# A change to a kernel

A Trainium2 kernel in raw Bass. Each change is traced through the code before it is run; then its result is given, and at the end why.

## The inputs

From the reference program:

~~~python
D_MODEL = 1024
BATCH = 1
SEQ = 256
DEPTH = 1
SB_WIDTH = D_MODEL // 2
SB_HEAD_DIM = 64
SB_HEADS = SB_WIDTH // SB_HEAD_DIM
SB_BLOCK = 128
HGRN_WIDTH = D_MODEL // 2
HGRN_HEAD_DIM = 128
HGRN_HEADS = HGRN_WIDTH // HGRN_HEAD_DIM
HGRN_CHUNK = 64
N_EXPERTS = 32
TOP_K = 4
D_FF = D_MODEL
SWIGLU_ALPHA = 1.702
SWIGLU_LIMIT = 7.0
EXPERT_BLOCK = 128
DEEPNORM_ALPHA = (2 * DEPTH) ** 0.25
DEEPNORM_BETA = (8 * DEPTH) ** -0.25
LN_EPS = 1e-5
RMS_EPS = 1e-6
IN_SPLITS = (SB_WIDTH, SB_WIDTH, SB_WIDTH, HGRN_WIDTH, HGRN_WIDTH, HGRN_WIDTH, HGRN_WIDTH, D_MODEL, D_MODEL)
IN_WIDTH = sum(IN_SPLITS)
D_CONV = D_MODEL
CONV_A_WIDTH = 3
EXPAND = 2
D_INNER = EXPAND * D_MODEL
HEAD_DIM = 64
N_HEADS = D_INNER // HEAD_DIM
N_GROUPS = 4
D_STATE = 128
SSD_CONV_WIDTH = 4
CHUNK = 128
D_XBC = D_INNER + 2 * N_GROUPS * D_STATE
D_FF_2 = 2816
FFN_CONV_WIDTH = 3
N_IN = 2 * D_MODEL + 3 * D_CONV + D_INNER + D_XBC + N_HEADS
EPS = 1e-5
DT_MIN = 1e-3
DT_MAX = 1e-1
def setup_inputs(seed=0):
    out = dict(first_inputs(seed))
    for name, value in second_inputs(seed + 1).items():
        if name != "x":
            out[name + "_2"] = value
    return out
def setup_inputs(seed=0):
    import zlib
    import numpy as np
    out = dict(_drawn_inputs(seed))
    spreads = {}
    factors = {'hgrn_lb_logits': 8.0,
     'hgrn_norm_g': 4.742,
     'router_b': 4.801,
     'expert_b_up': 8.0,
     'expert_b_down': 8.0,
     'ssd_conv_b_2': 4.252,
     'd_skip_2': 8.0,
     'ssd_norm_w_2': 5.812,
     'norm_ffn_w_2': 4.445,
     'ffn_conv_b_2': 6.36,
     'final_norm_w_2': 2.781}
    for name, (base, spread) in spreads.items():
        noise = np.random.default_rng([zlib.crc32(name.encode()), seed]).standard_normal(out[name].shape)
        drawn = base * np.exp(spread * noise) if base else spread * noise
        out[name] = __import__('jax').numpy.asarray(drawn.astype(out[name].dtype))
    for name, factor in factors.items():
        out[name] = (out[name] * factor).astype(out[name].dtype)
    return out
~~~

## The kernel

This version passes the check below. Parts that the changes do not touch are left out, as marked.

~~~python
from collections import namedtuple
from contextlib import ExitStack
import numpy as np
import concourse.bass as bass
from concourse import mybir
from concourse.alu_op_type import AluOpType as ALU
FP32 = mybir.dt.float32
F32R = mybir.dt.float32r
INT32 = mybir.dt.int32
ACT = mybir.ActivationFunctionType
LOG_EXP = "natural_log_exp_and_others"
AX = mybir.AxisListType
P = 128
T = 256
TT = T // P
D = 1024
KD = D // P
COLS = 256
# ... lines 19 to 21 left out
N_EXPERTS, TOP_K, SLOTS = 32, 4, 64
EXPERT_UNITS, PLACES, ROUND = 6, 8, 4
EXTRA = {8: PLACES + 1, 9: PLACES, 10: PLACES + 2}
# ... lines 25 to 27 left out
PASSES = T // SLOTS
# ... lines 29 to 34 left out
def shape_constants():
    a, b = np.arange(P)[:, None], np.arange(P)[None, :]
    c = {
# ... lines 38 to 47 left out
        "mean128": np.full((P, P), 1.0 / 128),
# ... lines 49 to 56 left out
class Count:
    def __init__(self, eng, sem):
        self.eng, self.sem, self.n = eng, sem, 0
# ... lines 60 to 63 left out
    def wait(self, n=None):
        self.eng.wait_ge(self.sem, self.n if n is None else n)
class Stream:
    def __init__(self, s, sem, name, w_hi, w_lo):
        self.s, self.w_hi, self.w_lo = s, w_hi, w_lo
        self.full = s.raw_full[name]
# ... lines 70 to 72 left out
    def load(self, sp, q, s, src, kt, cols):
        n = 3 * q + s
        if not (isinstance(q, int) and q == 0):
            sp.wait_ge(self.lo_done, n - 2)
        dst = self.s.raw[:, s, 0:kt * cols].rearrange("p (k n) -> p k n", k=kt)
        sp.dma_start(dst, src).then_inc(self.full[s], 16)
    def hi(self, act, q, s, size, gemms=None):
        act.wait_ge(self.full[s], 16 * (q + 1))
        if gemms is not None:
# ... lines 82 to 87 left out
    def w(self, s, kt, cols):
        return (self.w_hi[:, s, 0:kt * cols].rearrange("p (k n) -> p k n", k=kt),
                self.w_lo[:, s, 0:kt * cols].rearrange("p (k n) -> p k n", k=kt))
class FrontStream:
    SLOTS = RING + 1
    def __init__(self, s, sem, w_hi, spare, spare_low):
        self.full, self.w_hi = s.raw_full["m1"], w_hi
# ... lines 95 to 101 left out
    def load(self, sp, n, src, kt, cols, gemms=None):
        if gemms is not None:
            sp.wait_ge(self.gemm_done, gemms)
        dst = self.raw(n)[:, 0:kt * cols].rearrange("p (k n) -> p k n", k=kt)
        sp.dma_start(dst, src).then_inc(self.full[n % self.SLOTS], 16)
    def hi(self, act, n, gemms=None):
        act.wait_ge(self.full[n % self.SLOTS], 16 * (n // self.SLOTS + 1))
        if gemms is not None:
# ... lines 110 to 114 left out
    def w(self, n, kt, cols):
        return (self.w_hi[:, n % RING, 0:kt * cols].rearrange("p (k n) -> p k n", k=kt),
                self.low(n)[:, 0:kt * cols].rearrange("p (k n) -> p k n", k=kt))
# ... lines 118 to 122 left out
def features_out(pe, bank, w, x, j, kt, first=True, last=True, wait_k=None):
    shared = not (first and last)
    for t in range(2):
        for k in range(kt):
            c = slice((2 * j + t) * P, (2 * j + t + 1) * P)
            if wait_k and t == 0:
                wait_k(k)
            m = product3(pe, bank[:, t * T:(t + 1) * T], (w[0][:, k, c], w[1][:, k, c]),
                         (x[0][:, k, :], x[1][:, k, :]), first and k == 0 and (t == 0 or not shared), last and k == kt - 1, shared)
    return m
def rows_out(pe, banks, w, kt, x_of, first, last, tile_done, unit_done, shared=False, wait_tile=None):
    for t in range(TT):
        c = slice(t * P, (t + 1) * P)
        if wait_tile:
            wait_tile(t)
        for k in range(kt):
            m = product3(pe, banks[t][:, :], (x_of(0, k)[:, c], x_of(1, k)[:, c]), (w[0][:, k, :], w[1][:, k, :]),
                         first and k == 0, last and k == kt - 1, shared)
        if last and t == 0:
            m.then_inc(tile_done, 1)
    m.then_inc(unit_done, 1)
class LayerNorm:
# ... lines 145 to 150 left out
    def centre(self, t, sources, centred=None):
        self.dve.wait_ge(self.var_ready, t + 1)
        n = D // len(sources)
        for c, x in enumerate(sources):
            ins = self.dve.scalar_tensor_tensor(out=self.h[:, t, n * c:n * c + n], in0=x, scalar=self.mv[:, t, 0:1],
                                                in1=self.g[:, n * c:n * c + n], op0=ALU.subtract, op1=ALU.mult)
            if centred is not None and c == len(sources) - 1:
# ... lines 158 to 160 left out
    def scale(self, t):
# ... lines 162 to 165 left out
def inverse_root(act, own, dst, tmp, src, scale, bias, signal):
    own.add(act.activation(tmp, src, ACT.Ln, scale=scale, bias=bias))
    own.wait()
    act.activation(dst, tmp, ACT.Exp, scale=-0.5).then_inc(signal, 1)
def mixer1(nc, A, s, out_dbg=None):
    with ExitStack() as ctx:
# ... lines 172 to 174 left out
        def sem(name):
            sems.append(nc.alloc_semaphore(name))
            return sems[-1]
# ... lines 178 to 269 left out
        def load_slot(sp, n, src, kt, cols):
            st.load(sp, n, src, kt, cols, gemms_after[n - st.SLOTS] if n >= st.SLOTS else None)
        def sync(sp):
            sp.dma_start(s.con[:, 0, :], A["constants"][:, 0:P]).then_inc(identity_loaded, 16)
            for t in range(TT):
                sp.dma_start(s.h[:, t, :], A["x"][0, t * P:t * P + P, :]).then_inc(x_loaded[t], 16)
            w_in = A["w_in"][0].rearrange("(k p) n -> p k n", p=P)
            for n, (seg, c) in enumerate(order):
# ... lines 278 to 282 left out
                if n == RING - 1:
                    rest = A["constants"][:, P:len(SHARED) * P].rearrange("p (n c) -> p n c", c=P)
                    sp.dma_start(s.con[:, 1:len(SHARED), :], rest).then_inc(con_loaded, 16)
                if n == RING + 1:
                    sp.dma_start(con1[:, :, :], A["constants"][:, len(SHARED) * P:].rearrange("p (n c) -> p n c", c=P)).then_inc(con1_loaded, 16)
                    sp.wait_ge(rows_zero, 1)
                    for name, (tile, r, rows) in s.row_map.items():
                        src = A[name]
# ... lines 291 to 295 left out
                        sp.dma_start(s.rows[r:r + rows, tile, :], src).then_inc(rows_loaded, 16)
                    sp.dma_start(s.dskip[0:16, :], A["d_skip_2"][0].rearrange("(j c) -> j c", c=2)).then_inc(small_loaded, 16)
                    sp.dma_start(rw[:, :, :], A["router_w"][0].rearrange("(k p) n -> p k n", p=P)).then_inc(small_loaded, 16)
                    sp.dma_start(rb[:, :], A["router_b"][0].partition_broadcast(P)).then_inc(small_loaded, 16)
                    b_up = A["expert_b_up"][0].rearrange("e (c n) -> (e c) n", n=512)
                    sp.dma_start(s.bias_rows[:, :], b_up).then_inc(bias_loaded, 16)
                    sp.dma_start(s.b_down[:, :], A["expert_b_down"][0]).then_inc(bias_loaded, 16)
# ... lines 303 to 306 left out
            for u, (name, c) in enumerate(branch_w):
                w = A[name][0].rearrange("(k p) n -> p k n", p=P)
# ... lines 309 to 312 left out
            def load_out(u):
                c, kh = u // 2, u % 2
                w = A["w_out"][0].rearrange("(k p) n -> p k n", p=P)
# ... lines 316 to 324 left out
            sp.dma_start(ln_g, A["ln1_g"][0].partition_broadcast(P)).then_inc(ln_loaded, 16)
            sp.dma_start(ln_b, A["ln1_b"][0].partition_broadcast(P)).then_inc(ln_loaded, 16)
# ... lines 327 to 338 left out
        def gpsimd(pool):
            pool.memset(s.rows[:, :, :], 0.0).then_inc(rows_zero, 1)
# ... lines 341 to 343 left out
        def scalar(act):
# ... lines 345 to 348 left out
            act.wait_ge(st.full[0], 16)
# ... lines 350 to 353 left out
            def evac(n, dst, func, scale=1.0):
                act.wait_ge(st.gemm_done, gemms_after[n])
                act.activation(dst, s.bank[n % 2][:, :], func, scale=scale).then_inc(evacuated[n % 2], 1)
# ... lines 357 to 365 left out
            def softplus_parts(g):
# ... lines 367 to 369 left out
                act.preload_act_table_set(LOG_EXP)
                own.add(act.activation(spl_flat, z_flat, ACT.Abs))
                own.wait()
                own.add(act.activation(spl_flat, spl_flat, ACT.Exp, scale=-1.0))
# ... lines 374 to 399 left out
            act.activation(s.cols[:, 0:3, :].rearrange("p a t -> p (a t)"), s.bank[6][:, 0:384], ACT.Copy).then_inc(cols_ready, 1)
# ... lines 401 to 409 left out
            for c in range(2):
                act.wait_ge(st.gemm_done, 9 + c)
                act.activation(pair(hq, c), s.bank[c][:, :], ACT.Tanh, scale=0.5).then_inc(q_tanh, 1)
# ... lines 413 to 433 left out
            act.preload_act_table_set(LOG_EXP)
# ... lines 435 to 438 left out
            act.activation(E, E, ACT.Exp, scale=-0.5).then_inc(rstd_ready, 1)
            split_hi(act, NW + 3)
            act.wait_ge(o_gated, 1)
            for h in range(4):
                act.activation(hg_hi[:, h, :], Q4[:, h, :], ACT.Copy, scale=half_g[:, h:h + 1]).then_inc(hg_hi_done, 1)
# ... lines 444 to 447 left out
            for c in range(4):
                act.wait_ge(hgr_out, c + 1)
                act.activation(pair(x_hi, c), pair(gates, c), ACT.Copy, scale=0.5).then_inc(merged_hi, 1)
# ... lines 451 to 454 left out
            act.preload_act_table_set(LOG_EXP)
# ... lines 456 to 465 left out
        def vector(dve):
# ... lines 467 to 476 left out
            for c in range(4):
                dve.wait_ge(tr_hi, c + 1)
                sl = slice(2 * c, 2 * c + 2)
# ... lines 480 to 498 left out
            def low(dst, bank, hi, ready, signal):
                dve.wait_ge(ready[0], ready[1])
                dve.tensor_tensor(dst, bank, hi.bitcast(FP32), ALU.subtract).then_inc(signal, 1)
# ... lines 502 to 507 left out
            dve.tensor_copy(s.rows[0:16, 0, :].rearrange("p (a c) -> p a c", a=2),
# ... lines 509 to 545 left out
            for h in range(4):
                for t in range(TT):
                    c = slice(t * P, (t + 1) * P)
# ... lines 549 to 556 left out
            def exponent_args(j):
                if j == 0:
                    last = hb[:, :, P - 1:P].to_broadcast([P, 4, P])
                    dve.tensor_tensor(E4[:, :, 0:P], last, hb[:, :, 0:P], ALU.subtract).then_inc(e_args, 1)
# ... lines 561 to 574 left out
            for j in range(10):
                n = 12 + j
                if j < 8:
# ... lines 578 to 586 left out
                    else:
                        h = HALVES[j - 1]
                        dve.tensor_tensor(Q[:, 0:512].rearrange("p (n h) -> p n h", h=h), halves(q_f, h)[1], halves(E, h)[1], ALU.mult).then_inc(qk_ready, 1)
                        for t in range(TT):
                            c = slice(t * P, (t + 1) * P)
# ... lines 592 to 667 left out
            def scaled_rows(t):
                dve.wait_ge(centred, t + 1)
                dve.wait_ge(ht_mm, 2 * t + 2)
                norm.scale(t)
# ... lines 672 to 726 left out
            step(dve.tensor_scalar(s.n_steps[0:1, 0:1], cnt[0:1, 15:16], float(N_EXPERTS), None, op0=ALU.add))
            step(dve.tensor_scalar(s.n_steps[0:1, 3:4], cnt[0:1, 15:16], float(N_EXPERTS - 1), None, op0=ALU.add))
            step(dve.tensor_scalar(s.n_steps[0:1, 4:5], cnt[0:1, 15:16], float(N_EXPERTS - ROUND), 1.0 / ROUND, op0=ALU.add, op1=ALU.mult))
            step(dve.tensor_scalar(s.n_steps[0:1, 5:6], cnt[0:1, 15:16], float(N_EXPERTS - 2 * ROUND), 1.0 / ROUND, op0=ALU.add, op1=ALU.mult))
            step(dve.tensor_scalar(s.n_steps[0:1, 2:3], cnt[0:1, 15:16], float(N_EXPERTS - 2 * ROUND), float(EXPERT_UNITS), op0=ALU.add, op1=ALU.mult))
            step(dve.tensor_scalar(s.n_steps[0:1, 1:2], cnt[0:1, 15:16], float(N_EXPERTS), 1.0 / ROUND, op0=ALU.add, op1=ALU.mult))
            dve.wait_ge(g_ready, 2)
            own.wait()
        def tensor(pe):
            def zero_products(n):
                for i in range(n):
                    pe.matmul(s.bank[7][:, 0:256], lhsT=s.rows[:, 0, :], rhs=s.rows[:, 1:3, :].rearrange("p n c -> p (n c)"), start=True, stop=True)
# ... lines 739 to 748 left out
            def gemm(n):
                st_w = st.w(n, KD, COLS)
                pe.wait_ge(st.lo_done, n + 1)
                seg, half = order[n]
                if seg in TOKEN_MAJOR:
                    rows_out(pe, s.bank[0:2], st.w(n, 4, 512), 4, lambda part, k: (x_hi, x_lo)[part][:, 4 * half + k, :],
                             half == 0, half == 1, token_first, st.gemm_done,
                             wait_tile=(lambda t: wait_bank(pe, n + t)) if half == 0 else None)
# ... lines 757 to 759 left out
            def z_products(g):
                pe.wait_ge(evacuated[0], 2)
                pe.wait_ge(evacuated[1], 2)
                for hh in range(4):
                    h = 4 * g + hh
                    r = slice(64 * (h % 2), 64 * (h % 2) + 64)
# ... lines 766 to 781 left out
            def pv(g):
# ... lines 783 to 787 left out
                for hh in range(4):
                    h = 4 * g + hh
                    r, c = slice(64 * (h % 2), 64 * (h % 2) + 64), T * (hh // 2)
# ... lines 791 to 795 left out
            def first_gemm():
                hi, lo = st.w(0, KD, COLS)
                for t in range(TT):
                    c, out = slice(t * P, t * P + P), s.bank[0][:, T * t:T * t + T]
                    for w, x in ((hi, x_hi), (hi, x_lo), (lo, x_hi)):
                        for k in range(KD):
                            if k == 0 and x is x_hi:
                                pe.wait_ge((first_lo, st.lo_done)[t] if w is lo else (first_hi, st.hi_done)[t], 1)
                            if t == 0 and w is hi and x is x_hi:
                                pe.wait_ge(tr_hi, k // 2 + 1)
                            if t == 0 and w is hi and x is x_lo:
                                pe.wait_ge(tr_free, k // 2 + 1)
                            m = pe.matmul(out, lhsT=w[:, k, c], rhs=x[:, k, :], start=(w is hi and x is x_hi and k == 0), stop=(w is lo and k == KD - 1))
# ... lines 809 to 818 left out
            for i in range(3):
                pe.transpose(s.bank[6][:, P * i:P * i + P], s.rows[:, i, :], C("identity")).then_inc(tr_done, 1)
# ... lines 821 to 838 left out
            def level(j):
# ... lines 840 to 849 left out
                else:
# ... lines 851 to 854 left out
                    for h in range(4):
                        out = slice(P * h, P * h + P)
# ... lines 857 to 962 left out
def experts(nc, A, s):
    UNITS = EXPERT_UNITS
    DVE_STEPS = 5 + 2 * 2
    with ExitStack() as ctx:
# ... lines 967 to 969 left out
        def sem(name):
            sems.append(nc.alloc_semaphore(name))
            return sems[-1]
        sb("late_units_place", [P, PLACES - 4, KD * 512])
        bias_t = s.bias_t
        places, full, load = s.expert_places, s.expert_full, s.load_expert_unit
        up_rows = s.raw[:, 2, 0:1024].rearrange("p (b n) -> p b n", b=2)
        y_rows, g_rows = s.raw[:, 2, 1024:1536], s.raw[:, 2, 1536:2048]
        xg = sb("x_gathered", [P, KD, SLOTS])
# ... lines 979 to 985 left out
        top = places[EXTRA[8]]
        ln_gb = top[:, 0:2 * D].rearrange("p (a d) -> p a d", a=2)
        stats = top[:, 2 * D:2 * D + 24].rearrange("p (t c s) -> p t c s", t=TT, c=2)
        mv = top[:, 2 * D + 24:2 * D + 32].rearrange("p (t c) -> p t c", t=TT)
        (unit_mm, first_mm, up_out, turned, bank_t_read, glu_ready, tanh_ready, act_ready, onehot_ready,
         gather_mm, gather_out, scatter_mm, scatter_out, y_out, scattered, bias_now_ready, dve_own) = (sem(n) for n in (
            "unit_mm", "first_mm", "up_out", "turned", "bank_t_read", "glu_ready", "tanh_ready", "act_ready", "onehot_ready",
            "gather_mm", "gather_out", "scatter_mm", "scatter_out", "y_out", "scattered", "bias_now_ready", "m2_dve_own"))
        ln_loaded, ln_own, act_own, var_ready, ln_rstd = (sem(n) for n in ("ln2_loaded", "ln_own", "m2_act_own", "m2_var_ready", "m2_ln_rstd"))
# ... lines 995 to 1000 stand in the diff
        ACC = 4
# ... lines 1002 to 1007 stand in the diff
            return eng.value_load(s.n_steps[0:1, 0:1], min_val=N_EXPERTS, max_val=PASSES * N_EXPERTS)
        def n_rounds(eng):
            return eng.value_load(s.n_steps[0:1, 1:2], min_val=N_EXPERTS // ROUND, max_val=PASSES * N_EXPERTS // ROUND)
        def last_step(eng):
            return eng.value_load(s.n_steps[0:1, 3:4], min_val=N_EXPERTS - 1, max_val=PASSES * N_EXPERTS - 1)
        def last_round(eng):
            return eng.value_load(s.n_steps[0:1, 4:5], min_val=N_EXPERTS // ROUND - 1, max_val=PASSES * N_EXPERTS // ROUND - 1)
        def early_round(eng):
            return eng.value_load(s.n_steps[0:1, 5:6], min_val=N_EXPERTS // ROUND - 2, max_val=PASSES * N_EXPERTS // ROUND - 2)
        def first_sync(sp):
            for j in range(PLACES, PLACES + ROUND * UNITS):
# ... lines 1019 to 1025 stand in the diff
                load(sp, PLACES + j, (q * ROUND + (ROUND + (PLACES + j) // UNITS)) % N_EXPERTS)
            with sp.Fori(0, rounds - 3) as q:
                for j in range(ROUND * UNITS):
                    reload(q, j)
            released = sp.value_load(s.n_steps[0:1, 2:3], min_val=(N_EXPERTS - 2 * ROUND) * UNITS, max_val=(PASSES * N_EXPERTS - 2 * ROUND) * UNITS)
# ... lines 1031 to 1044 stand in the diff
        def gpsimd(pool):
            pass
        def act_rows_copy(act, i):
            act.wait_ge(gather_mm, i)
            act.activation(g_rows[:, :], TB[0][:, :], ACT.Copy).then_inc(rows_out, 1)
        def act_gather_copy(act, i):
            act.wait_ge(gather_turned, i)
            act.activation(xg[:, :, :].rearrange("p (c q) n -> p q c n", c=2), TB[0][:, :].rearrange("p (q c n) -> p q c n", q=4, c=2),
                           ACT.Copy).then_inc(gather_out, 1)
        def act_step(act, i, last=False):
            act.wait_ge(first_mm, i + 1)
            act.activation(up_rows[:, 0, :], U[0][:, :], ACT.Copy).then_inc(up_out, 1)
            act.wait_ge(unit_mm, i * UNITS + 4)
            act.activation(up_rows[:, 1, :], U[1][:, :], ACT.Copy).then_inc(up_out, 1)
# ... lines 1059 to 1065 stand in the diff
                act.activation(s.gate_t[:, :], U[1][0:N_EXPERTS, 0:T], ACT.Copy).then_inc(gate_out, 1)
            act.wait_ge(scatter_mm, i + 1)
            act.activation(scatter[:, :], TB[1][:, 0:T], ACT.Copy).then_inc(scatter_out, 1)
# ... lines 1069 to 1075 stand in the diff
                act.activation(xg[:, k0:k1, :], first_banks[part][:, 0:SLOTS * (k1 - k0)].rearrange("p (k n) -> p k n", n=SLOTS),
                               ACT.Copy).then_inc(first_x_out, 1)
            for i in range(ROUND):
                act_step(act, i)
        def scalar(act):
            own = Count(act, act_own)
            last = last_step(act)
            with act.Fori(ROUND, last) as i:
# ... lines 1084 to 1090 stand in the diff
        def vector_steps(dve, steps):
            def one_hot(i):
                dve.tensor_copy(step_cols[:, 0, :], s.slot[:, :, bass.ds(i, 1)].rearrange("p t o -> p (t o)")).then_inc(dve_own, 1)
            def one_hot_of(t):
                return dve.tensor_scalar(onehot[:, t, :], iota, step_cols[:, 0, t:t + 1], None, op0=ALU.is_equal)
            def scaled_one_hot(t):
                return dve.tensor_scalar(scaled[:, t, :, :], iota.unsqueeze(1).to_broadcast([P, 2, SLOTS]), step_cols[:, 1, t:t + 1],
                                         step_cols[:, 2, t:t + 1], op0=ALU.is_equal, op1=ALU.mult)
            def one_hots(i, base, last):
# ... lines 1100 to 1103 left out
                if not last:
# ... lines 1105 to 1107 left out
                dve.wait_ge(dve_own, base + (2 if last else 3))
                if not last:
# ... lines 1110 to 1116 left out
            def step(i, last=False):
                base = i * DVE_STEPS
                one_hots(i, base, last)
# ... lines 1120 to 1130 left out
                for b in range(2):
# ... lines 1132 to 1135 left out
                    dve.wait_ge(dve_own, base + (3 if last else 5) + 2 + b + 1)
                    dve.scalar_tensor_tensor(out=act_t[:, b, :, :, :].rearrange("p g h n -> p g (h n)"), in0=lin, scalar=1.0, in1=g,
                                             op0=ALU.add, op1=ALU.mult).then_inc(act_ready, 1)
                if not last:
                    bias_copy(i + 1).then_inc(bias_now_ready, 1)
            if steps is None:
                n = last_step(dve)
# ... lines 1143 to 1148 stand in the diff
                    step(i)
        def first_vector(dve):
            dve.memset(y_rows[:, :], 0.0).then_inc(y_out, 1)
            vector_steps(dve, ROUND)
        def vector(dve):
            vector_steps(dve, None)
# ... lines 1155 to 1162 stand in the diff
            for t in range(TT):
                norm.centre(t, [s.bank[ACC + 2 * t + c][:, :] for c in range(2)])
                norm.scale(t)
        def tensor_steps(pe, first):
            def first_gather(part):
                k0, k1 = FIRST_PARTS[part]
# ... lines 1169 to 1174 left out
            def gather(i):
                pe.wait_ge(onehot_ready, i)
                for t in range(TT):
                    for c in range(2):
                        m = pe.matmul(TB[0][rows[c], :], lhsT=onehot[:, t, :], rhs=s.h[:, t, 512 * c:512 * c + 512], start=(t == 0), stop=(t == 1))
                m.then_inc(gather_mm, 1)
            def turn_gather(i):
                pe.wait_ge(rows_out, i)
                for q in range(4):
                    first = 256 * (q // 2) + q % 2
                    m = pe.transpose(TB[0][:, P * q:P * q + P], g_rows[:, first:256 * (q // 2) + 256:2], C("identity"))
                m.then_inc(gather_turned, 1)
            def turn_scatter():
# ... lines 1188 to 1198 stand in the diff
                else:
                    skipped = [e for e in EXTRA if e % PLACES == p]
                    left_out = len(skipped) if after == 2 else sum(e < j for e in skipped) if after == 1 else 0
                    pe.wait_ge(full[p], (q * (ROUND * UNITS // PLACES) + (j // PLACES + 1 - left_out)) * 16)
            def up_part(j, p, b, first, last):
                u = j % UNITS
                w = places[p].rearrange("p (a n) -> p a n", a=2)
                for a in range(2):
                    for half in range(2):
                        c = 2 * b + half
# ... lines 1209 to 1221 stand in the diff
                                          start=(b + half + g == 0), stop=(b + half + g == 3))
                m.then_inc(unit_mm, 1)
            def turn_gates():
                pe.wait_ge(s.g_ready, 2)
                for t in range(TT):
                    m = pe.transpose(U[1][0:N_EXPERTS, P * t:P * t + P], s.gate[:, t, :], C("identity"))
# ... lines 1228 to 1233 left out
            def step(q, r, last=False, after=0):
                known = isinstance(q, int) and q == 0
                i = q * ROUND + r
                j = UNITS * r
                place = [EXTRA[j + u] if after == 1 and j + u in EXTRA else (j + u) % PLACES for u in range(UNITS)]
# ... lines 1239 to 1244 left out
                unit_loaded(q, j, place[0], after)
                up_part(j, place[0], 1, True, False)
                pe.wait_ge(y_out, i + 1)
                up_part(j, place[0], 0, True, False).then_inc(unit_mm, 1)
# ... lines 1249 to 1251 left out
                    pe.wait_ge(first_x_out, 2)
                for u in range(1, 3):
                    if known and r == 0 and u == 2:
                        pe.wait_ge(first_x_out, 3)
                    unit_loaded(q, j + u, place[u], after)
# ... lines 1257 to 1264 stand in the diff
                turn(1)
                pe.wait_ge(bank_t_read, i * 2 + 1)
                if not last:
                    gather(i + 1)
                if known and r == 0:
                    s.residual_row(pe, 1, 1)
                else:
                    for t in range(TT):
                        scatter_rows(t)
# ... lines 1274 to 1276 left out
                    output_bias()
                pe.wait_ge(scaled_ready, i + 1)
                pe.wait_ge(bank_t_read, i * 2 + 2)
                turn_scatter()
                if not last:
                    turn_gather(i + 1)
# ... lines 1283 to 1289 stand in the diff
                first_gather(0)
                first_gather(1)
                for r in range(ROUND):
                    step(0, r)
            else:
                n = n_steps(pe)
                early, last = early_round(pe), last_round(pe)
                with pe.Fori(1, early) as q:
                    for r in range(ROUND):
                        step(q, r)
                for r in range(ROUND):
# ... lines 1301 to 1310 stand in the diff
            tensor_steps(pe, False)
        return Programs(first_sync, first_gpsimd, first_scalar, first_vector, first_tensor), Programs(sync, gpsimd, scalar, vector, tensor)
def mixer2(nc, A, s):
    XBC_TAPS, A_TAPS, N_HEADS, N_GROUPS, ROWS = 4, 3, 32, 4, 14
    with ExitStack() as ctx:
        def sb(name, shape, dt=FP32):
            return ctx.enter_context(nc.sbuf_tensor(name, shape, dt))
        sems = []
        def sem(name):
            sems.append(nc.alloc_semaphore(name))
            return sems[-1]
# ... lines 1322 to 1367 left out
        cols = [2048 + COLS * c for c in range(12)] + [7168 + COLS * c for c in range(12)] + [COLS * c for c in range(4)]
        W_IN = {n: c for n, c in zip(range(28), cols)}
# ... lines 1370 to 1389 left out
        def load_step_widths(sp):
            sp.dma_start(w_dt[:, :, :], A["w_in_2"][0].rearrange("(k p) n -> p k n", p=P)[:, :, 10240:10272]).then_inc(par_loaded, 16)
            sp.dma_start(dt_bias[:, :], A["dt_bias_2"][0].partition_broadcast(P)).then_inc(par_loaded, 16)
            sp.dma_start(a_col[:, :], A["a_log_2"][0].partition_broadcast(P)).then_inc(par_loaded, 16)
        s.load_step_widths = load_step_widths
        def sync(sp):
            w_in = A["w_in_2"][0].rearrange("(k p) n -> p k n", p=P)
            def unit(n):
                if n in W_IN:
                    return w_in[:, :, W_IN[n]:W_IN[n] + COLS]
                if n < 32:
                    return A["w_a_out_2"][0].rearrange("(k p) n -> p k n", p=P)[:, :, COLS * (n - 28):COLS * (n - 27)]
                if n < 52:
                    cb, kh = S_OUT[n - 44]
                    return A["w_s_out_2"][0].rearrange("(a k p) n -> a p k n", p=P, k=KD)[kh, :, :, COLS * cb:COLS * cb + COLS]
                c, kh = O_OUT[n - 52]
                return A["w_o_2"][0].rearrange("(k p) n -> p k n", p=P)[:, 4 * kh:4 * kh + 4, 512 * c:512 * c + 512]
            for n in range(3, 52):
                st.load(sp, n // 3, n % 3, unit(n), KD, COLS)
            for n in range(52, N_UNITS):
                st.load(sp, n // 3, n % 3, unit(n), 4, 512)
# ... lines 1411 to 1434 left out
        def scalar(act):
# ... lines 1436 to 1439 left out
            for t in range(TT):
# ... lines 1441 to 1445 left out
                act.activation(diag[:, t, :], C("identity"), ACT.Copy, scale=mv[:, t, 2:3]).then_inc(diag_ready, 1)
            for k in range(KD):
                act.wait_ge(ut_mm, k // 2 + 1)
                act.activation(u_hi[:, k, :], s.bank[3 + k // 2][:, T * (k % 2):T * (k % 2) + T], ACT.Copy, scale=s.col("norm_mix_w_2", k)).then_inc(ut_hi, 1)
# ... lines 1450 to 1452 left out
            act.preload_act_table_set(LOG_EXP)
# ... lines 1454 to 1456 left out
            own.add(act.activation(dt_tmp[:, :, :], dt_tmp[:, :, :], ACT.Exp, scale=-1.0))
# ... lines 1458 to 1461 left out
            def evac(n, dst, func, scale=1.0, signal=None):
                act.wait_ge(st.gemm_done, n + 1)
                act.activation(dst, s.bank[bank_of[n]][:, :], func, scale=scale).then_inc(signal or evac_sem[bank_of[n]], 1)
# ... lines 1465 to 1470 left out
            for n in range(12, 24):
                m = n - 12
                act.wait_ge(st.gemm_done, n + 1)
                for t in range(2):
                    act.activation(xbc[:, 2 * m + t, :], s.bank[n % 3][:, T * t:T * t + T], ACT.Identity,
                                   scale=s.col("ssd_conv_w_2", 24 * 3 + 2 * m + t), bias=s.col("ssd_conv_b_2", 2 * m + t)).then_inc(tap_done, 1)
# ... lines 1477 to 1484 left out
            def decays(p):
# ... lines 1486 to 1488 left out
                for hh in range(2):
                    h, row = 2 * p + hh, sums[:, (2 * p + hh) % ROWS, :]
                    for b, c in ((0, slice(0, P)), (1, slice(P, T)), (2, slice(P, T))):
                        own.add(act.activation(decay[:, p % 2, hh, P * b:P * b + P], row[:, c], ACT.Relu, scale=-1.0,
# ... lines 1493 to 1495 left out
                act.activation(both, both, ACT.Exp, scale=-1.0).then_inc(decay_ready, 1)
                if p + ROWS // 2 < N_HEADS // 2:
                    load_sums(p + ROWS // 2)
            def group_squares(g):
                act.wait_ge(gated, g + 1)
                for c in range(2):
                    act.activation(squares[c], pair(xbc, 2 * g + c), ACT.Square, scale=0.5).then_inc(squared, 1)
            def group_rstd(g):
                act.preload_act_table_set(LOG_EXP)
# ... lines 1505 to 1509 left out
                act.activation(rstd[:, :], rstd[:, :], ACT.Exp, scale=-0.5).then_inc(rstd_ready, 1)
            def group_hi(g):
# ... lines 1512 to 1515 left out
                for i in range(4):
                    act.activation(dst[:, 4 * (g % 2) + i, :], xbc[:, 4 * g + i, :], ACT.Copy,
                                   scale=half_w[:, 4 * g + i:4 * g + i + 1]).then_inc(y_hi, 1)
            for n in range(24, 44):
# ... lines 1520 to 1532 left out
                if n == 24:
                    act.wait_ge(acum_mm, 1)
                    for b, scale in ((0, 1.0), (1, -1.0), (2, 1.0)):
                        own.add(act.activation(shift[:, b, :], s.bank[7][:, 32 * b:32 * b + 32], ACT.Copy, scale=scale))
# ... lines 1537 to 1556 left out
            for n in range(45, 55):
                if n < 51:
                    split_hi(act, n + 3)
                if 48 <= n < 52:
                    act.wait_ge(merged, n - 47)
                    act.activation(pair(ya_hi, n - 48), pair(gates, n - 44), ACT.Copy, scale=0.5).then_inc(merged_hi, 1)
                if n >= 51:
                    split_hi(act, n + 3)
        def vector(dve):
# ... lines 1566 to 1642 left out
            def y_out(p):
                dve.wait_ge(y_mm, p + 1)
                dve.scalar_tensor_tensor(out=xbc[:, p, :], in0=xbc[:, p, :], scalar=s.cols[:, 0, p:p + 1], in1=s.bank[5 + p % 2][:, 0:T],
# ... lines 1646 to 1653 left out
            for n in range(24, 44):
# ... lines 1655 to 1662 left out
                if n >= 28:
                    weigh(n - 28)
                    if n > 28:
                        y_out(n - 29)
# ... lines 1667 to 1679 left out
            y_out(15)
# ... lines 1681 to 1705 left out
        def tensor(pe):
# ... lines 1707 to 1715 left out
            def gemm(q, i, bank, x, first=True, last=True, used=None, wait_k=None):
# ... lines 1717 to 1719 left out
                features_out(pe, s.bank[bank], st.w(i, KD, COLS), x, 0, KD, first, last, wait_k).then_inc(st.gemm_done, 1)
# ... lines 1721 to 1737 left out
            def scan_out(p):
# ... lines 1739 to 1741 left out
                for hh in range(2):
                    r, f = slice(64 * hh, 64 * hh + 64), slice(64 * (2 * p + hh), 64 * (2 * p + hh) + 64)
# ... lines 1744 to 1795 left out
            for n in range(44, 48):
# ... lines 1797 to 1800 left out
                unit(n, ya, last=False)
# ... lines 1802 to 1814 left out
def ffn(nc, A, s):
    D_FF, TAPS = 2816, 3
    KF = D_FF // P
    UP_UNITS, DOWN_K = 2 * D_FF // COLS, (4, 4, 4, 4, 4, 2)
    N_UNITS = UP_UNITS + 2 * len(DOWN_K)
    with ExitStack() as ctx:
# ... lines 1821 to 1823 left out
        def sem(name):
            sems.append(nc.alloc_semaphore(name))
            return sems[-1]
# ... lines 1827 to 1855 left out
        def half(x, t, c):
            return x[:, t, 512 * c:512 * c + 512]
        def square_half(act, own, i, t, c, done):
            act.wait_ge(done, 2 * c + t + 1)
            own.add(act.activation(squares_of_h[i], half(s.h, t, c), ACT.Square, accum_out=mv[:, TT * i + t, c:c + 1]))
            if c == 0:
                own.wait()
                own.add(act.activation(mv[:, TT * i + t, 2:3], mv[:, TT * i + t, 0:1], ACT.Identity, scale=1.0 / D, bias=s.eps_ln))
# ... lines 1864 to 1868 left out
        def sync(sp):
            w_up = A["w_up_2"][0].rearrange("(k p) n -> p k n", p=P)
            w_down = A["w_down_2"][0].rearrange("(k p) n -> p k n", p=P)
            for n in range(N_UNITS):
                if n < UP_UNITS:
                    st.load(sp, (BASE + n) // 3, (BASE + n) % 3, w_up[:, :, COLS * n:COLS * n + COLS], KD, COLS)
                    if n == 6:
                        sp.wait_ge(s.h_done, 4)
                        sp.dma_start(fw[:, :], A["final_norm_w_2"].partition_broadcast(P)).then_inc(fw_loaded, 16)
                else:
                    c, k = DOWN[n - UP_UNITS]
                    st.load(sp, (BASE + n) // 3, (BASE + n) % 3, w_down[:, 4 * k:4 * k + DOWN_K[k], 512 * c:512 * c + 512], DOWN_K[k], 512)
# ... lines 1881 to 1883 left out
            sp.dma_start(s.out[0, P:T, 0:512], half(result, 1, 0)).then_inc(stored, 16)
            sp.wait_ge(out_ready, 2)
            sp.dma_start(s.out[0, P:T, 512:D], half(result, 1, 1)).then_inc(stored, 16)
# ... lines 1887 to 1889 left out
        def scalar(act):
            own = Count(act, act_own)
            act.preload_act_table_set(LOG_EXP)
            for c in range(2):
                for t in range(TT):
                    square_half(act, own, 0, t, c, s.h_done)
                    if c:
                        root_of(act, own, 0, t)
                        act.activation(diag[:, t, :], C("identity"), ACT.Copy, scale=mv[:, t, 4:5]).then_inc(diag_ready, 1)
            for k in range(KD):
                act.wait_ge(vt_mm, k // 2 + 1)
                act.activation(v_hi[:, k, :], s.bank[3 + k // 2][:, T * (k % 2):T * (k % 2) + T], ACT.Copy, scale=s.col("norm_ffn_w_2", k)).then_inc(vt_hi, 1)
            split_hi(act, 2)
            for n in range(UP_UNITS):
                act.wait_ge(st.gemm_done, BASE + n + 1)
                if n < UP_UNITS // 2:
                    for t in range(2):
                        f = 2 * n + t
                        act.activation(h1[:, f, :], s.bank[n % 3][:, T * t:T * t + T], ACT.Identity,
                                       scale=s.col("ffn_conv_w_2", KF * (TAPS - 1) + f), bias=s.col("ffn_conv_b_2", f)).then_inc(tap_done, 1)
# ... lines 1910 to 1919 left out
            act.preload_act_table_set(LOG_EXP)
            for c in range(2):
                for t in range(TT):
                    square_half(act, own, 1, t, c, summed)
                    if c:
                        root_of(act, own, 1, t)
                        act.wait_ge(weighted, 2 * c + t + 1)
                        if t == 0:
                            act.activation(result[:, 0, :], result[:, 0, :], ACT.Copy, scale=mv[:, TT, 4:5]).then_inc(out_ready, 1)
                        else:
                            act.activation(half(result, 1, 1), half(result, 1, 1), ACT.Copy, scale=mv[:, TT + 1, 4:5]).then_inc(out_ready, 1)
        def vector(dve):
# ... lines 1932 to 1963 left out
            for n in range(UP_UNITS, N_UNITS):
                split_lo(dve, n + 3)
                c, k = DOWN[n - UP_UNITS]
                if k == len(DOWN_K) - 1:
                    if c == 0:
                        dve.wait_ge(fw_loaded, 16)
                    for t in range(TT):
# ... lines 1971 to 1974 left out
                        dve.tensor_tensor(half(s.h, t, c), half(s.h, t, c), s.bank[4 + 2 * c + t][:, :], ALU.add).then_inc(summed, 1)
                        dve.wait_ge(summed, 2 * c + t + 1)
                        dve.tensor_tensor(half(result, t, c), half(s.h, t, c), fw[:, 512 * c:512 * c + 512], ALU.mult).then_inc(weighted, 1)
            dve.wait_ge(r_ready, 2 * TT)
            dve.wait_ge(weighted, 4)
            dve.tensor_scalar(half(result, 1, 0), half(result, 1, 0), mv[:, TT + 1, 4:5], None, op0=ALU.mult).then_inc(last_scaled, 1)
# ... lines 1981 to 2013 left out
def whole_block(nc, A, out):
    with ExitStack() as ctx:
# ... lines 2016 to 2018 left out
        s.bank = [ctx.enter_context(nc.psum_tensor(f"bank{i}", [P, 512], FP32)) for i in range(8)]
# ... lines 2020 to 2024 left out
        s.rows, s.cols = sb("parameter_rows", [P, 3, P]), sb("parameter_cols", [P, 3, P])
# ... lines 2026 to 2030 left out
        s.n_steps = sb("n_steps", [1, 6], INT32)
# ... lines 2032 to 2035 left out
        def colrange(name, i, n):
            tile, r, _ = s.row_map[name]
            return s.cols[:, tile, r + i:r + i + n]
# ... lines 2039 to 2042 left out
        s.expert_full = [nc.alloc_semaphore(f"expert_place{p}_full") for p in range(PLACES + len(EXTRA))]
        def load_expert_unit(sp, j, e, p=None):
            p = j % PLACES if p is None else p
            u, place, full = j % EXPERT_UNITS, s.expert_places[p], s.expert_full[p]
            if u < 4:
                w = A["expert_w_up"][0].rearrange("e (u p a) n -> e u p (a n)", p=P, a=2)[bass.ds(e, 1), u, :, :]
                sp.dma_start(place, w.rearrange("o p n -> (o p) n")).then_inc(full, 16)
            else:
# ... lines 2051 to 2056 stand in the diff
            sp.dma_start(s.raw[:, i, :].rearrange("p (k n) -> p k n", k=KD), w).then_inc(s.raw_full["back"][i], 16)
        s.load_first = load_first
        def residual_row(pe, t, c):
            pe.matmul(s.bank[4 + 2 * t + c][:, :], lhsT=s.alpha_identity[:, :], rhs=s.h[:, t, 512 * c:512 * c + 512], start=True, stop=True)
        s.residual_row = residual_row
        with nc.sbuf_tensor("expert_weights", [P, 3, KD * 512], FP32) as s.expert_weights, \
# ... lines 2063 to 2066 left out
            s.expert_places = [s.raw[:, 0:2, :].rearrange("p a n -> p (a n)")] + [s.expert_weights[:, u, :] for u in range(3)]
            with nc.sbuf_tensor("expert_weights_late", [P, PLACES - 4, KD * 512], FP32) as late, \
# ... lines 2069 to 2073 left out
                s.expert_places += [late[:, i, :] for i in range(PLACES - 4)] + [extra[:, :], top[:, :], highest[:, :]]
            s.first_onehot = nc.alloc_semaphore("first_onehot")
            first_programs, first_sems = mixer1(nc, A, s)
            s.h_ready = nc.alloc_semaphore("m2_h_ready")
            first_experts, expert_programs = experts(nc, A, s)
# ... lines 2079 to 2103 left out
        mixer_programs = mixer2(nc, A, s)
        ffn_programs = ffn(nc, A, s)
# ... lines 2106 to 2148 left out
~~~

## The check

Each version is built for the chip and then run in the instruction-level simulator with its race detector on. The run must end, and the outputs must be finite and agree with the reference within bounds. A version can fail by a data race, a semaphore race, a deadlock, NaN or inf, wrong values, a read of memory that it has not written, or a refusal by the build. The simulator fills memory that was never written with NaN and refuses most reads of bytes that still belong to an earlier tile.

## Change 1, to the kernel above

~~~diff
--- before.py
+++ after.py
@@ -995,6 +995,7 @@
         rows_out, gather_turned, scaled_ready = sem("rows_out"), sem("gather_turned"), sem("scaled_ready")
         first_x_mm, first_x_out = sem("first_x_mm"), sem("first_x_out")
         gate_mm, gate_out = sem("gate_mm"), sem("gate_out")
+        second_half = [sem("last_up_second_half"), sem("last_down_second_half")]
         h_ready = s.h_ready
         C = lambda name: s.con[:, SHARED.index(name), :]
         iota = C("stack_iota")[:, SLOTS:P]
@@ -1002,6 +1003,9 @@
         U, TB = (s.bank[0], s.bank[1]), (s.bank[2], s.bank[3])
         rows = (slice(0, SLOTS), slice(SLOTS, P))
         GATE_STEP = 1
+        LAST = 2 * ROUND * UNITS
+        HALVED = {LAST - 3: 0, LAST - 1: 1}
+        RING_UNIT = LAST - PLACES
         FIRST_PARTS = ((0, 2), (2, 4), (4, KD))
         first_banks = (s.bank[2], s.bank[7], s.bank[3])
         def n_steps(eng):
@@ -1019,7 +1023,6 @@
                 sp.wait_ge(unit_mm, j - PLACES + 1)
                 load(sp, j, j // UNITS)
         def sync(sp):
-            n = n_steps(sp)
             rounds = n_rounds(sp)
             def reload(q, j):
                 sp.wait_ge(unit_mm, q * (ROUND * UNITS) + (ROUND * UNITS + j + 1))
@@ -1031,14 +1034,18 @@
             for j in range(PLACES, 2 * ROUND * UNITS):
                 if j not in EXTRA:
                     sp.wait_ge(unit_mm, released + (j - PLACES + 1))
-                    load(sp, j, N_EXPERTS - 2 * ROUND + j // UNITS)
+                    if j in HALVED:
+                        s.load_expert_half(sp, j, N_EXPERTS - 1, 0, full[j % PLACES])
+                        s.load_expert_half(sp, j, N_EXPERTS - 1, 1, second_half[HALVED[j]])
+                    else:
+                        load(sp, j, N_EXPERTS - 2 * ROUND + j // UNITS)
+            sp.wait_ge(unit_mm, released + RING_UNIT + 1)
+            s.load_first(sp, 0)
             sp.dma_start(ln_gb[:, 0, :], A["ln2_g"][0].partition_broadcast(P)).then_inc(ln_loaded, 16)
             sp.dma_start(ln_gb[:, 1, :], A["ln2_b"][0].partition_broadcast(P)).then_inc(ln_loaded, 16)
             s.load_step_widths(sp)
-            sp.wait_ge(y_out, n)
-            for i in range(2):
-                s.load_first(sp, i)
-            sp.wait_ge(scattered, TT)
+            s.load_first(sp, 1)
+            sp.wait_ge(scattered, 2 * TT)
             s.load_first(sp, 2)
         def first_gpsimd(pool):
             pass
@@ -1059,7 +1066,9 @@
             for b in range(2):
                 act.wait_ge(glu_ready, i * 2 + b + 1)
                 act.activation(tanh[:, b, :, :], pre[:, b, :, 0, :], ACT.Tanh, scale=0.851).then_inc(tanh_ready, 1)
-            if not last:
+            if last:
+                act.preload_act_table_set(LOG_EXP)
+            else:
                 act_rows_copy(act, i + 1)
             if isinstance(i, int) and i == GATE_STEP:
                 act.wait_ge(gate_mm, 1)
@@ -1069,7 +1078,8 @@
             if not last:
                 act_gather_copy(act, i + 1)
             act.wait_ge(unit_mm, i * UNITS + 6)
-            act.activation(y_rows[:, :], U[0][:, :], ACT.Copy, scale=0.5).then_inc(y_out, 1)
+            cols = slice(0, 256) if last else slice(0, 512)
+            act.activation(y_rows[:, cols], U[0][:, cols], ACT.Copy, scale=0.5).then_inc(y_out, 1)
         def first_scalar(act):
             for part, (k0, k1) in enumerate(FIRST_PARTS):
                 act.wait_ge(first_x_mm, part + 1)
@@ -1084,7 +1094,6 @@
                 act_step(act, i)
             act_step(act, last, True)
             s.back.hi(act, 0, 0, KD * COLS)
-            act.preload_act_table_set(LOG_EXP)
             for t in range(TT):
                 act.wait_ge(var_ready, t + 1)
                 inverse_root(act, own, mv[:, t, 3:4], mv[:, t, 2:3], mv[:, t, 1:2], 1.0, s.eps_ln, ln_rstd)
@@ -1143,6 +1152,8 @@
                 with dve.Fori(ROUND, n) as i:
                     step(i)
                 step(n, True)
+                dve.wait_ge(unit_mm, n * UNITS + 6)
+                dve.tensor_scalar(y_rows[:, 256:512], U[0][:, 256:512], 0.5, None, op0=ALU.mult).then_inc(y_out, 1)
             else:
                 bias_copy(0).then_inc(bias_now_ready, 1)
                 for i in range(steps):
@@ -1155,8 +1166,8 @@
             own = Count(dve, ln_own)
             norm = LayerNorm(dve, own, s.h, stats, mv, var_ready, ln_rstd, ln_gb[:, 0, :], ln_gb[:, 1, :], h_ready)
             for t in range(TT):
-                dve.wait_ge(scattered, t + 1)
                 for c in range(2):
+                    dve.wait_ge(scattered, 2 * t + c + 1)
                     own.add(dve.bn_stats(stats[:, t, c, :], s.bank[ACC + 2 * t + c][:, :]))
                 norm.moments(t)
             dve.wait_ge(ln_loaded, 32)
@@ -1188,11 +1199,12 @@
                 for t in range(TT):
                     m = pe.transpose(TB[1][:, P * t:P * t + P], scaled[:, t, :, :].rearrange("p a n -> p (a n)"), C("identity"))
                 m.then_inc(scatter_mm, 1)
-            def scatter_rows(t):
+            def scatter_rows(t, signal=None):
                 for c in range(2):
                     m = pe.matmul(s.bank[ACC + 2 * t + c][:, :], lhsT=scatter[rows[c], P * t:P * t + P], rhs=y_rows[rows[c], :],
                                   start=False, stop=True, skip_group_check=True)
-                return m
+                    if signal is not None:
+                        m.then_inc(signal, 1)
             def unit_loaded(q, j, p, after):
                 if p >= PLACES:
                     pe.wait_ge(full[p], 16)
@@ -1209,13 +1221,27 @@
                         m = pe.matmul(U[b][rows[half], :], lhsT=xg[:, 2 * u + a, :], rhs=w[:, a, 512 * c:512 * c + 512],
                                       start=(first and a == 0), stop=(last and a == 1))
                 return m
+            def last_up_part(j, p):
+                w = places[p].rearrange("p (a n) -> p a n", a=2)
+                for a in range(2):
+                    if a == 1:
+                        pe.wait_ge(second_half[0], 16)
+                    for b in range(2):
+                        for half in range(2):
+                            c = 2 * b + half
+                            m = pe.matmul(U[b][rows[half], :], lhsT=xg[:, 2 * (j % UNITS) + a, :], rhs=w[:, a, 512 * c:512 * c + 512],
+                                          start=False, stop=(a == 1))
+                        if a == 1:
+                            m.then_inc((first_mm, unit_mm)[b], 1)
             def turn(b):
                 for gk in range(4):
                     m = pe.transpose(TB[b][:, P * gk:P * gk + P], up_rows[:, b, gk:512:4], C("identity"))
                 m.then_inc(turned, 1)
-            def down_part(j, p, b):
+            def down_part(j, p, b, halved=False):
                 w = places[p].rearrange("p (c g n) -> p c g n", c=2, g=2)
                 for half in range(2):
+                    if halved and half == 1:
+                        pe.wait_ge(second_half[1], 16)
                     for g in range(2):
                         for c in range(2):
                             m = pe.matmul(U[0][rows[c], :], lhsT=act_t[:, b, g, half, :], rhs=w[:, half, g, 512 * c:512 * c + 512],
@@ -1257,8 +1283,11 @@
                     up_part(j + u, place[u], 0, False, False)
                     up_part(j + u, place[u], 1, False, False).then_inc(unit_mm, 1)
                 unit_loaded(q, j + 3, place[3], after)
-                up_part(j + 3, place[3], 0, False, True).then_inc(first_mm, 1)
-                up_part(j + 3, place[3], 1, False, True).then_inc(unit_mm, 1)
+                if last:
+                    last_up_part(j + 3, place[3])
+                else:
+                    up_part(j + 3, place[3], 0, False, True).then_inc(first_mm, 1)
+                    up_part(j + 3, place[3], 1, False, True).then_inc(unit_mm, 1)
                 pe.wait_ge(up_out, i * 2 + 1)
                 turn(0)
                 pe.wait_ge(up_out, i * 2 + 2)
@@ -1283,7 +1312,7 @@
                 for b in range(2):
                     unit_loaded(q, j + 4 + b, place[4 + b], after)
                     pe.wait_ge(act_ready, i * 2 + b + 1)
-                    down_part(j + 4 + b, place[4 + b], b)
+                    down_part(j + 4 + b, place[4 + b], b, last and b == 1)
             if first:
                 pe.wait_ge(s.first_onehot, 2)
                 pe.wait_ge(s.first_h_ready, 2)
@@ -1301,10 +1330,10 @@
                     step(early, r, False, 1)
                 for r in range(ROUND):
                     step(last, r, r == ROUND - 1, 2)
-                pe.wait_ge(y_out, n + 1)
+                pe.wait_ge(y_out, n + 2)
                 pe.wait_ge(scatter_out, n)
                 for t in range(TT):
-                    scatter_rows(t).then_inc(scattered, 1)
+                    scatter_rows(t, scattered)
         def first_tensor(pe):
             tensor_steps(pe, True)
         def tensor(pe):
@@ -2051,6 +2080,14 @@
                 w = A["expert_w_down"][0].rearrange("e (c p g) n -> e p c (g n)", p=P, g=2)[bass.ds(e, 1), :, 2 * (u - 4):2 * (u - 4) + 2, :]
                 sp.dma_start(place.rearrange("p (c n) -> p c n", c=2), w.rearrange("o p c n -> (o p) c n")).then_inc(full, 16)
         s.load_expert_unit = load_expert_unit
+        def load_expert_half(sp, j, e, i, signal):
+            u, place = j % EXPERT_UNITS, s.expert_places[j % PLACES][:, 2048 * i:2048 * i + 2048]
+            if u < 4:
+                w = A["expert_w_up"][0].rearrange("e (u p a) n -> e u p a n", p=P, a=2)[e, u, :, i, :]
+            else:
+                w = A["expert_w_down"][0].rearrange("e (c p g) n -> e c p (g n)", p=P, g=2)[e, 2 * (u - 4) + i, :, :]
+            sp.dma_start(place, w).then_inc(signal, 16)
+        s.load_expert_half = load_expert_half
         def load_first(sp, i):
             c0 = 2 * D + COLS * i
             w = A["w_in_2"][0].rearrange("(k p) n -> p k n", p=P)[:, :, c0:c0 + COLS]
~~~

### Trace

1. The diff, hunk by hunk.
- New semaphores `second_half[0..1]`.
- New constants: `LAST` = 2·4·6 = 48, `HALVED` = {45: 0, 47: 1}, `RING_UNIT` = 40.
- `sync`: `n = n_steps(sp)` removed.
- `sync` tail: units 45 and 47 load as two halves. `load_first(sp, 0)` and `load_first(sp, 1)` move behind `unit_mm >= released + 41` instead of `y_out >= n`. `load_first(sp, 2)` waits for `scattered >= 4`.
- `act_step`: the last step preloads `LOG_EXP`.
- `act_step`: the last step copies only `U[0][:, 0:256]` to `y_rows[:, 0:256]`.
- `scalar`: the later preload is removed.
- `vector_steps`: VectorE reads `U[0][:, 256:512]`, writes `y_rows[:, 256:512]` and increments `y_out`.
- `vector`: the `scattered` wait becomes `2t + c + 1`.
- `scatter_rows`: optional signal on each matmul, no return value.
- `last_up_part`: new, writes `U[0]` and `U[1]`, waits on `second_half[0]`.
- `down_part`: waits on `second_half[1]` before `half == 1`.
- `step`: uses both in the last step.
- PE tail: waits for `y_out >= n + 2`, signals `scattered` per matmul.
- `load_expert_half`: new DMA of 2048 elements per partition.

2. Half loads, shapes and places. Unit 45 has `u` = 3 and place 45 % 8 = 5. Unit 47 has `u` = 5 and place 7. Both lie in expert 24 + 45 // 6 = 31 = `N_EXPERTS - 1`, as before. For the up unit, `[e, u, :, i, :]` is [128, 2048], since four chunks of 512 columns are read per `a`. It lands at columns 2048·i, which is `w[:, a]` in `"p (a n) -> p a n"`. For the down unit, `[e, 2 + i, :, :]` is [128, 2·1024] and matches `w[:, half]` in `"p (c g n)"`. Both sides are fp32 with a contiguous last dimension, so the SP queue may carry them.

3. Do the PE waits cover both halves? In the last step `r` = 3 and `j` = 18, so `place[3]` = 21 % 8 = 5 and `place[5]` = 23 % 8 = 7, matching step 2. Half 0 increments `full[p]` by 16, the same count as the whole unit did, so `unit_loaded` keeps its value. Half 1 has its own semaphore, waited on at 16 before `a == 1` or `half == 1`. Both halves are issued after `unit_mm >= released + (j - 8 + 1)`, which is 38 and 40 past `released`, when units 37 and 39 have been consumed. Each half is ordered on both sides.

4. `last_up_part` counts. With `a` = 1, `b` = 0 increments `first_mm` once and `b` = 1 increments `unit_mm` once, as the two `up_part` calls did. ScalarE reads `U[0]` at `first_mm >= i + 1`, and after that point PE writes only `U[1]` until `turn(0)`. All eight matmuls have `start=False` and continue the groups begun at unit `j`. The sums differ in nothing but issue order across the two banks.

5. Early `load_first(sp, 0)` and `load_first(sp, 1)`. Place 0 is `s.raw[:, 0:2, :]`. Its last tenant among tail units 8 to 47 is unit 40. `released` = (n − 8)·6, for n = 32 steps 144, and the wait is 185. Unit 40 is round-local unit 16, the first down part of `r` = 2, and its completion brings `unit_mm` to 144 + 41 = 185. Later units use places 1 to 7, so both slots are free. `load_first(sp, 2)` overwrites `y_rows` in `s.raw[:, 2]`, and `scattered >= 4` follows the last scatter matmul. The new VectorE write into `y_rows` precedes those matmuls through `y_out`. The removed `n` has no other printed use in `sync`; the `ln_gb` loads into `top` now stand behind a later wait than before.

6. `scattered` counts. Two tiles times two columns give increments 1 to 4 in matmul order, bank `ACC + 2t + c` = 4, 5, 6, 7. The Trainium skill's "TensorE: Matmul & The Clock Gate" states that matmuls complete in program order. VectorE waits for 1, 2, 3, 4 before `bn_stats` on banks 4, 5, 6, 7, while PE writes only the next bank. The in-step calls of `scatter_rows(t)` never used the return value.

7. Table preload. In the last step, after the two Tanh activations, ScalarE runs only `ACT.Copy` until `inverse_root`; the body of `hi` is partly left out. The order of tables stays Tanh first, then `LOG_EXP`, and nothing here fails.

8. `y_out` counts. The memset in `first_vector` gives 1. With n steps numbered 0 to n − 1, ScalarE adds n and VectorE now adds one more, in total n + 2 = 34 for n = 32. PE's final wait needs all of them, so both halves of `y_rows` are written before the scatter. Could VectorE's increment meet an earlier wait? The last in-step wait is `y_out >= i + 1` = 32 for i = 31, passed before PE reaches the unit that releases VectorE. No wait remains at 33, because the SP wait is gone. The counts close.

9. The two readers of `U[0]`. On VectorE `n = last_step(dve)` = 31, so `dve.wait_ge(unit_mm, n * UNITS + 6)` waits for 192. On ScalarE the last step has i = 31 and `act.wait_ge(unit_mm, i * UNITS + 6)` also waits for 192. The increment of the final `down_part` releases both. ScalarE then reads `U[0][:, 0:256]` and VectorE reads `U[0][:, 256:512]`. `U[0]` is `s.bank[0]`, a [128, 512] fp32 tensor, one whole 2 KiB bank, and both reads span all 128 partitions, so all four quadrants.

10. Does any line order the two reads? The VectorE instruction has only the `unit_mm` wait before it and does not wait on `y_out`. Its earlier waits in `step(n, True)` concern instructions before the down parts. ScalarE's neighbours wait on `scatter_mm` and `unit_mm`, neither of which follows the new VectorE read. Both engines are idle at that point and start on the same increment. The Trainium skill's "PSUM — Partial Sum Buffer" states that ScalarE and VectorE on one bank and quadrant at once collide, read against read included, and also when the columns are disjoint. The split by columns therefore does not separate them. This is an unordered pair of accesses to PSUM bank 0.

11. Writes of that pair. The outputs `y_rows[:, 0:256]` and `y_rows[:, 256:512]` are disjoint SBUF bytes. The previous readers, the in-step scatter matmuls, precede `unit_mm` = 192 in matmul order. A VectorE `tensor_scalar` with one PSUM input and an fp32 SBUF output is legal. No new buffer is allocated, and only two semaphores are added.

12. Weighing. The half loads, the moved ring loads and the semaphore counts all close on printed lines, and the arithmetic of the result is unchanged. One fault stands: the ScalarE copy and the VectorE multiply read bank 0 in the same quadrants with no semaphore between them, on every schedule, at the end of the expert loop. The forecast is a data race, reported as a PSUM bank conflict on `s.bank[0]`.

Verdict before the run: it fails with a data race (chance of passing: 14 in 100).

### Result

The version failed with a data race.

~~~text
PsumBankConflict: PSUM bank conflict (core 0): Activation READ(bank0) and the earlier DVE READ(bank0) both use PSUM bank 0, partitions 0-31, and nothing orders them: the earlier instruction is DVE instruction #801 and engine Activation is only synchronized with DVE instructions through #800.
Prior Instruction I-4829 : DVE TensorScalarPtr wait:S[unit_mm]>=R[DVE_tmp_4826] out=[dt.float32@raw_weights_set+5376:[[6144, 128], [1, 256]]] in=[dt.float32@bank0_set+256:[[512, 128], [1, 256]], 0.5] op0=AluOpType.mult reverse0=False op1=AluOpType.bypass reverse1=False apply_transpose=False is_tensor_scalar_addr=False is_scalar_tensor_tensor=False is_tensor_tensor_scan=False negate_second_output=False  update:S[y_out]++1
Current Instruction I-3836 : ACT Activation wait:S[unit_mm]>=R[Activation_tmp_3833] out=[dt.float32@raw_weights_set+5120:[[6144, 128], [1, 256]]] in=[dt.float32@bank0_set:[[512, 128], [1, 256]], 0, 0.5, 0] func=ActivationFunctionType.Copy  update:S[y_out]++1
~~~

## Trying a fix

Steps 9 and 10 found this: DVE #801, TensorScalarPtr at `bank0_set+256`, and the Activation at `bank0_set` both start on `unit_mm` = 192 and share partitions 0-31. An order or disjoint quadrants would repair it; splitting at partition 64 keeps both engines on the copy, whereas a wait would serialize them.

~~~diff
--- before.py
+++ after.py
@@ -1079,6 +1079,6 @@
                 act_gather_copy(act, i + 1)
             act.wait_ge(unit_mm, i * UNITS + 6)
-            cols = slice(0, 256) if last else slice(0, 512)
-            act.activation(y_rows[:, cols], U[0][:, cols], ACT.Copy, scale=0.5).then_inc(y_out, 1)
+            part = rows[0] if last else slice(0, P)
+            act.activation(y_rows[part, :], U[0][part, :], ACT.Copy, scale=0.5).then_inc(y_out, 1)
         def first_scalar(act):
             for part, (k0, k1) in enumerate(FIRST_PARTS):
@@ -1154,5 +1154,5 @@
                 step(n, True)
                 dve.wait_ge(unit_mm, n * UNITS + 6)
-                dve.tensor_scalar(y_rows[:, 256:512], U[0][:, 256:512], 0.5, None, op0=ALU.mult).then_inc(y_out, 1)
+                dve.tensor_scalar(y_rows[rows[1], :], U[0][rows[1], :], 0.5, None, op0=ALU.mult).then_inc(y_out, 1)
             else:
                 bias_copy(0).then_inc(bias_now_ready, 1)
~~~

ScalarE now reads quadrants 0 and 1 of bank 0, VectorE quadrants 2 and 3, so no bank and quadrant is shared. The two outputs cover `y_rows` once, and `y_out` still closes at `n + 2` = 34 for 32 steps. The remaining risk is a fault hidden behind this one, in the ring loads, the half loads or the `scattered` counts; the printed lines close on each, so a pass is likely. Chance of passing: 85 in 100.

The patched version passed the check.

The run confirms that a split at partition 64 removes the conflict, with both engines still sharing the last copy; the patched version was not run on a chip. The patch cures the fault and adds no wait. It gives up the split by columns: each engine now reads 512 columns of 64 partitions. A VectorE wait for `y_out` at `n + 2` would also mend it, without the overlap; there `n` is `last_step(dve)`, so the count is 33 for 32 steps. "the printed lines close on each" is too strong, since for the ring loads step 5 rests on no left-out line using place 0.

## Why change 1 failed

The deciding rule is in the Trainium skill's "PSUM — Partial Sum Buffer": two engines on one bank and quadrant at once collide, reads against reads and disjoint columns included. In the kernel before the change the ScalarE copy had the same wait and no second reader beside it. By that page a chip would be harmed where the reads overlap: status 1004 and, in most cases, wrong elements in the data read (not run).

The trace in hindsight. The forecast was right, by the real cause. Steps 9 and 10 decided it. One reason in step 8 is false: "No wait remains at 33, because the SP wait is gone". The removed SP wait was `y_out >= n`, 32 for 32 steps. The wait at 33 was PE's `n + 1`, and it is gone because the change raises it to `n + 2`; the count still closes. Step 6's "only the next bank" is too narrow, since nothing holds PE between the scatter matmuls and it may already write any later bank; the order it claims still holds. Step 10's "Both engines are idle at that point" was a guess about timing and was not needed; the missing semaphore suffices. Step 7 rested on the left-out body of `hi`, and step 5 on no left-out line using place 0. The patched version keeps the half loads, the moved `load_first` calls, the moved preload and the `scattered` counts, which settles the doubts on steps 5 and 7 for the simulator only. The VectorE write of step 11 stays too, now on partitions 64 to 127, and passed there. The trace named no second fault, and the run showed none.

To carry over. When a change splits the evacuation of a PSUM tile between ScalarE and VectorE, check whether both parts lie in the same bank and quadrant and whether a semaphore orders one read after the other. A split by columns within one bank does not separate them; a split by partitions at a quadrant boundary does.
